# A change to a kernel

A Trainium2 kernel in Tile for eight cores. Each change is traced through the code before it is run; then its result is given, and at the end why.

## The inputs

From the reference program:

~~~python
D_MODEL = 2048
BATCH = 1
SEQ = 256
DEPTH = 1
MLSTM_HEADS = 8
MLSTM_QK_DIM = 128
MLSTM_V_DIM = 256
MLSTM_QK_WIDTH = MLSTM_HEADS * MLSTM_QK_DIM
MLSTM_V_WIDTH = MLSTM_HEADS * MLSTM_V_DIM
CHUNK = 64
CONV_WIDTH = D_MODEL
CONV_GROUPS = 16
CONV_K = 3
EPS = 1e-6
SPLIT_WIDTHS = (
    MLSTM_QK_WIDTH, MLSTM_QK_WIDTH,
    MLSTM_V_WIDTH, MLSTM_V_WIDTH, MLSTM_V_WIDTH,
    MLSTM_HEADS, MLSTM_HEADS,
    CONV_WIDTH, CONV_WIDTH, CONV_WIDTH, CONV_WIDTH,
    D_MODEL, D_MODEL,
)
IN_WIDTH = sum(SPLIT_WIDTHS)
kernel_name = "hybrid_mlstm_shortconv_gated_block"
_drawn_inputs = setup_float32
def setup_float32(seed: int = 0) -> dict:
    key = jax.random.key(0)
    ks = jax.random.split(key, 16)
    d = D_MODEL
    nrm = jax.random.normal
    x = nrm(ks[0], (BATCH, SEQ, d), jnp.float32)
    c = nrm(ks[1], (BATCH, d), jnp.float32)
    norm1_w = 1.0 + 0.05 * nrm(ks[2], (DEPTH, d), jnp.float32)
    w_ada = 0.3 * d ** -0.5 * nrm(ks[3], (DEPTH, d, 3 * d), jnp.float32)
    b_ada = 0.02 * nrm(ks[4], (DEPTH, 3 * d), jnp.float32)
    w_in = d ** -0.5 * nrm(ks[5], (DEPTH, d, IN_WIDTH), jnp.float32)
    b_in = 0.02 * nrm(ks[6], (DEPTH, IN_WIDTH), jnp.float32)
    offs = _split_offsets()
    f_off = offs[6]
    b_in = b_in.at[:, f_off:f_off + MLSTM_HEADS].add(jnp.linspace(3.0, 6.0, MLSTM_HEADS, dtype=jnp.float32))
    conv_w = CONV_K ** -0.5 * nrm(ks[7], (DEPTH, CONV_K, CONV_WIDTH), jnp.float32)
    headnorm_w = 1.0 + 0.05 * nrm(ks[8], (DEPTH, MLSTM_V_WIDTH), jnp.float32)
    w_proj_a = MLSTM_V_WIDTH ** -0.5 * nrm(ks[9], (DEPTH, MLSTM_V_WIDTH, d), jnp.float32)
    w_proj_b = CONV_WIDTH ** -0.5 * nrm(ks[10], (DEPTH, CONV_WIDTH, d), jnp.float32)
    w_out = d ** -0.5 * nrm(ks[11], (DEPTH, d, d), jnp.float32)
    normf_w = 1.0 + 0.05 * nrm(ks[12], (d,), jnp.float32)
    return {"x": x, "c": c, "norm1_w": norm1_w, "w_ada": w_ada, "b_ada": b_ada,
            "w_in": w_in, "b_in": b_in, "conv_w": conv_w, "headnorm_w": headnorm_w,
            "w_proj_a": w_proj_a, "w_proj_b": w_proj_b, "w_out": w_out, "normf_w": normf_w}
def setup_float32(seed=0):
    import zlib
    import numpy as np
    out = dict(_drawn_inputs(seed))
    spreads = {}
    factors = {'norm1_w': 5.51, 'b_ada': 4.959, 'headnorm_w': 200.0}
    for name, (base, spread) in spreads.items():
        noise = np.random.default_rng([zlib.crc32(name.encode()), seed]).standard_normal(out[name].shape)
        drawn = base * np.exp(spread * noise) if base else spread * noise
        out[name] = __import__('jax').numpy.asarray(drawn.astype(out[name].dtype))
    for name, factor in factors.items():
        out[name] = (out[name] * factor).astype(out[name].dtype)
    return out
def setup_inputs():
    return {k: jnp.asarray(v).astype(jnp.bfloat16) for k, v in setup_float32(0).items()}
~~~

## The kernel

This version passes the check below.

~~~python
from concourse import mybir
import concourse.bass as bass
from concourse.libnrt import PhysicalAddress, get_dma_mask_from_physical, logical_to_physical_core_id
ALL = ("core_a", "core_b", "hbm")
ACT = mybir.ActivationFunctionType
OP = mybir.AluOpType
AX = mybir.AxisListType
BF = mybir.dt.bfloat16
F32 = mybir.dt.float32
ET = mybir.EngineType
D = 2048
S = 256
OQ, OK_, OV, OO, OZA, OI = 0, 1024, 2048, 4096, 6144, 8192
OU, OB, OC, OZB, OGA, OGB = 8208, 10256, 12304, 14352, 16400, 18448
EPS = 1e-6
def input_shard_spec():
    return {
        "x": (None, None, ALL),
        "norm1_w": (None, ALL),
        "conv_w": (None, None, ALL),
        "headnorm_w": (None, ALL),
        "w_proj_a": (None, None, ALL),
        "w_proj_b": (None, None, ALL),
        "w_out": (None, None, ALL),
        "normf_w": (ALL,),
    }
def kernel(tc, ins, outs):
    nc = tc.nc
    sb_ctx = tc.sbuf_pool(name="sb", bufs=1)
    ps_ctx = tc.psum_pool(name="ps", bufs=1)
    with sb_ctx as sb, ps_ctx as psp:
        with tc.manual_schedule():
            _body(tc, nc, sb, psp, ins, outs[0])
def _body(tc, nc, sb, psp, ins, out):
    def T(name, shape, dt=BF, tag=None):
        return sb.tile(shape, dt, name=name, tag=tag or name)
    def P(name, shape, dt=F32, tag=None, bufs=None):
        kw = {}
        if bufs:
            kw["bufs"] = bufs
        return psp.tile(shape, dt, name=name, tag=tag or name, **kw)
    x_d = ins["x"][0]
    win = ins["w_in"][0]
    b_in = ins["b_in"][0]
    wada = ins["w_ada"][0]
    SYNC = mybir.DependencyInfo(mybir.DependencyClass.Sync, mybir.DependencyReason.DATA)
    bulk = []
    def load(dst, src, after=None, limit=12288):
        d = nc.sync.dma_start(out=dst, in_=src)
        if after is None:
            ahead = dst.free_nbytes()
            for prev, n in reversed(bulk):
                ahead += n
                if ahead > limit:
                    after = prev
                    break
        if after is not None:
            tc.add_manual_dep(d.ins, after.ins.name, SYNC, reason="bulk load order")
        bulk.append((d, dst.free_nbytes()))
        return d
    x_sb = T("x_sb", [128, 2, 256])
    rows1 = T("rows1", [64, 128])
    rows0 = T("rows0", [2, 128])
    wif = T("wif", [128, 2, 16])
    dum = T("dum", [128, 2], F32)
    identf = T("identf", [128, 128], F32)
    nc.gpsimd.memset(identf[:], 0.0)
    nc.gpsimd.affine_select(out=identf[:], in_=identf[:], pattern=[[-1, 128]], compare_op=OP.not_equal,
                            fill=1.0, base=0, channel_multiplier=1)
    ident = T("ident", [128, 128])
    nc.gpsimd.tensor_copy(ident[:], identf[:])
    nc.scalar.dma_start(out=x_sb[:], in_=x_d.rearrange("(b p) c -> p b c", p=128))
    nc.scalar.dma_start(out=rows1[0:16, :], in_=ins["c"][0].rearrange("(j p) -> j p", p=128))
    nc.scalar.dma_start(out=rows1[16:64, :], in_=ins["b_ada"][0].rearrange("(j p) -> j p", p=128))
    nc.scalar.dma_start(out=rows0[:], in_=ins["norm1_w"][0].rearrange("(j p) -> j p", p=128))
    warmt = T("warmt", [128, 128])
    nc.vector.memset(warmt[:], 0.0)
    nc.vector.memset(dum[:], 0.0)
    nc.scalar.activation(dum[:, 0:1], dum[:, 1:2], ACT.Silu)
    pid = nc.sync.partition_id()
    odd = pid % 2
    def cols(src, off, width, k0, kn):
        return src[k0 * 128:(k0 + kn) * 128, bass.ds(pid * width + off, width)].rearrange("(k p) c -> p k c", p=128)
    wa = [T("wa%d" % i, [128, 16, 256], tag="wa%d" % i) for i in range(2)]
    for i in (1, 0):
        for k0, kn in ((0, 4), (4, 4), (8, 4), (12, 4)):
            load(wa[i][:, k0:k0 + kn, :], cols(wada, i * 2048, 256, k0, kn), limit=8192)
    wv = T("wv", [128, 2, 8, 272])
    def load_v(j, starts, after=None):
        for r0 in starts:
            load(wv[:, j, r0:r0 + 4, 0:256],
                 win[:, bass.ds(pid * 256 + OV, 256)].rearrange("(r j p) c -> j p r c", j=2, p=128)[j][:, r0:r0 + 4, :],
                 after=after, limit=8192)
    load_v(0, (0, 4))
    load_v(1, (0,))
    def wload(name, off, width=256, n=2, tag=None):
        t = T(name, [128, 16, width], tag=tag)
        kk = 16 // n
        for i in range(n):
            load(t[:, i * kk:(i + 1) * kk, :], cols(win, off, width, i * kk, kk))
        return t
    rows2 = T("rows2", [24, 128])
    bvo = T("bvo", [128, 528])
    nfw = T("nfw", [128, 256])
    ssxall = T("ssxall", [128, 8, 2], F32)
    hT = [T("hT%d" % j, [128, 8, 256]) for j in range(2)]
    hball = T("hball", [128, 8, 512])
    haall = T("haall", [128, 8, 512])
    mall0 = T("mall0", [128, 8, 2, 128])
    mall1 = [T("mall1%d" % j, [128, 8, 128]) for j in range(2)]
    wifall = T("wifall", [128, 8, 32])
    qkr = T("qkr", [128, 3, 256])
    zall = [T("zall%d" % b, [128, 8, 256]) for b in range(2)]
    ssall = [T("ssall%d" % b, [128, 8, 2 + b], F32) for b in range(2)]
    shared = [ssxall, *hT, hball, haall, mall0, *mall1, wifall, qkr, *zall, *ssall]
    with tc.collective(replica_groups=[list(range(8))], shared_outs=[t[:] for t in shared],
                       sems=len(shared) + 2) as cc:
        sems = list(cc.sems)
        def allgather(dst, src, pat="R p f -> S p R f"):
            s = sems.pop(0)
            inc = cc.remote_dma_broadcast_einops(dst[:], src, remote_sem=s, repeat=pat)
            cc.wait_inc(s, inc, acquire=[dst[:]])
        def allgather_parts(dst, src, parts, sem, inc=0):
            for c0, c1 in parts:
                inc += cc.remote_dma_broadcast_einops(dst[:, :, c0:c1], src[:, c0:c1], remote_sem=sem,
                                                      repeat="R p f -> S p R f")
            return inc
        def swap_heads(t):
            s = sems.pop(0)
            for arm in tc.SwitchCoreId([ET.Pool], n=128):
                rank = arm.logical % 8
                me, it = (logical_to_physical_core_id(arm.logical - rank + r, arm.node_id_4) for r in (rank, rank ^ 1))
                pa = PhysicalAddress.from_phys(it, node_id=arm.node_id_4)
                cc.remote_dma(t[:, 2, :], t[:, 1 - rank % 2, :], remote_sem=s, pid=pa.pnc, routing_id=pa.rid,
                              dma_engine_mask=get_dma_mask_from_physical(me, it))
                cc.wait_inc(s, get_dma_mask_from_physical(it, me).bit_count(), acquire=[t[:, 2, :]])
        pid_act = nc.scalar.partition_id()
        pid_pool = nc.gpsimd.partition_id()
        pid_dve = nc.vector.partition_id()
        odd_dve = pid_dve % 2
        zero4 = T("zero4", [128, 64])
        nc.vector.memset(zero4[:], 0.0)
        neghalf = T("neghalf", [128, 2], F32)
        nc.vector.memset(neghalf[:], -0.5)
        epsc = T("epsc", [128, 1], F32)
        nc.vector.memset(epsc[:], EPS)
        onesf = T("onesf", [128, 128], F32)
        nc.vector.memset(onesf[:], 1.0)
        onesb = T("onesb", [128, 128])
        nc.vector.memset(onesb[:], 1.0)
        nc.scalar.dma_start(out=wif[:],
                            in_=win[bass.ds(pid_act * 256, 256), OI:OI + 16].rearrange("(j p) c -> p j c", p=128))
        warm = P("warm", [128, 128], tag="warm", bufs=1)
        def warmup(n):
            for _ in range(n):
                nc.tensor.matmul(warm[:], lhsT=warmt[:], rhs=warmt[:], start=True, stop=True)
        ssx = T("ssx", [128, 2], F32)
        junk = T("junk", [128, 2, 256])
        nc.vector.scalar_tensor_tensor(out=junk[:, 0, :], in0=x_sb[:, 0, :], scalar=1.0, in1=x_sb[:, 0, :], op0=OP.mult,
                                       op1=OP.mult, accum_out=ssx[:, 0:1])
        nc.scalar.activation(junk[:, 1, :], x_sb[:, 1, :], ACT.Square, accum_out=ssx[:, 1:2])
        allgather(ssxall, ssx[:])
        warmup(14)
        crp = P("crp", [128, 64], BF, tag="tp", bufs=2)
        nc.tensor.transpose(crp[:], rows1[:], ident[0:64, 0:64])
        csil = T("csil", [128, 16])
        nc.scalar.activation(csil[:], crp[:, 0:16], ACT.Silu)
        ncol = T("ncol", [128, 8], F32)
        nc.vector.tensor_copy(ncol[:, 0:6].rearrange("p (i j) -> p i j", i=3),
                              crp[:, 16:64].rearrange("p (i j) -> p i j", i=3)[:, :, bass.ds(pid_dve * 2, 2)])
        nc.vector.tensor_scalar(out=ncol[:, 2:4], in0=ncol[:, 2:4], scalar1=1.0, scalar2=None, op0=OP.add)
        modp = P("modp", [128, 4, 16], tag="small", bufs=1)
        def modmm(i, k0, kn, last=False):
            for k in range(k0, k0 + kn):
                for j in range(2):
                    nc.tensor.matmul(modp[:, 2 * i + j, :], lhsT=wa[i][:, k, j * 128:(j + 1) * 128],
                                     rhs=csil[:, k:k + 1].to_broadcast([128, 16]), start=False,
                                     stop=(last and k == 15 and j == 1), skip_group_check=True)
        nc.tensor.matmul(modp[:].rearrange("p a b -> p (a b)"), lhsT=ident[:], rhs=zero4[:], start=True, stop=False,
                         skip_group_check=True)
        rstd = T("rstd", [128, 2], F32)
        nc.vector.tensor_reduce(out=rstd[:], in_=ssxall[:].rearrange("p r b -> p b r"), axis=AX.X, op=OP.add)
        nc.vector.tensor_scalar(out=rstd[:], in0=rstd[:], scalar1=1.0 / D, scalar2=EPS, op0=OP.mult, op1=OP.add)
        nc.gpsimd.tensor_tensor(out=rstd[:], in0=rstd[:], in1=neghalf[:], op=OP.pow)
        allgather(wifall, wif[:].rearrange("p j c -> p (j c)"))
        nc.gpsimd.dma_start(out=rows2[14:16, :],
                            in_=b_in[bass.ds((pid_pool % 2) * (OK_ - OQ) + (pid_pool // 2) * 256 + OQ, 256)]
                            .rearrange("(j p) -> j p", p=128))
        for j in range(2):
            nc.gpsimd.dma_start(
                out=rows2[j * 6:(j + 1) * 6, :],
                in_=b_in[OU:].rearrange("(s c) -> s c", c=2048)[:, bass.ds(pid_pool * 256 + j * 128, 128)])
        nc.gpsimd.dma_start(out=rows2[12:14, :],
                            in_=b_in[bass.ds(pid_pool * 256 + OZA, 256)].rearrange("(j p) -> j p", p=128))
        nc.gpsimd.dma_start(out=rows2[16:22, :], in_=ins["conv_w"][0].rearrange("k (j p) -> (k j) p", p=128))
        nc.gpsimd.dma_start(out=rows2[22:24, :], in_=ins["headnorm_w"][0].rearrange("(j p) -> j p", p=128))
        xs = T("xs", [128, 2, 256])
        warmup(6)
        modmm(1, 0, 4)
        warmup(3)
        modmm(1, 4, 4)
        warmup(4)
        modmm(1, 8, 4)
        nrp = P("nrp", [128, 2], BF, tag="tp", bufs=2)
        nc.tensor.transpose(nrp[:], rows0[:], ident[0:2, 0:2])
        nc.vector.tensor_copy(ncol[:, 6:8], nrp[:])
        warmup(4)
        modmm(1, 12, 4)
        warmup(5)
        modmm(0, 0, 4)
        for b in range(2):
            nc.vector.tensor_scalar(out=xs[:, b, :], in0=x_sb[:, b, :], scalar1=rstd[:, b:b + 1], scalar2=None,
                                    op0=OP.mult)
        xtp = P("xtp", [128, 2, 256], BF, tag="acc", bufs=4)
        for j in range(2):
            for b in range(2):
                nc.tensor.transpose(xtp[:, j, b * 128:(b + 1) * 128], xs[:, b, j * 128:(j + 1) * 128], ident[:])
        xTn = T("xTn", [128, 2, 256], F32)
        for j in range(2):
            nc.vector.tensor_scalar(out=xTn[:, j, :], in0=xtp[:, j, :], scalar1=ncol[:, 6 + j:7 + j], scalar2=None,
                                    op0=OP.mult)
        modmm(0, 4, 4)
        warmup(5)
        modmm(0, 8, 4)
        warmup(5)
        modmm(0, 12, 4, last=True)
        warmup(30)
        mods = T("mods", [128, 4], F32)
        hown = T("hown", [128, 2, 256])
        modl = nc.vector.tensor_add(mods[:], modp[:, :, 0], ncol[:, 0:4])
        for b in range(2):
            nc.vector.tensor_scalar(out=hown[:, 0, b * 128:(b + 1) * 128], in0=xTn[:, 0, b * 128:(b + 1) * 128],
                                    scalar1=mods[:, 2:3], scalar2=mods[:, 0:1], op0=OP.mult, op1=OP.add)
        nc.scalar.activation(hown[:, 1, :], xTn[:, 1, :], ACT.Identity, bias=mods[:, 1:2], scale=mods[:, 3:4])
        for j in range(2):
            for b in range(2):
                allgather(hT[j][:, :, b * 128:(b + 1) * 128], hown[:, j, b * 128:(b + 1) * 128])
        umask = T("umask", [128, 256], F32)
        nc.gpsimd.memset(umask[:], 1.0)
        nc.gpsimd.affine_select(out=umask[:, 0:128], in_=umask[:, 0:128], pattern=[[1, 128]], compare_op=OP.is_ge,
                                fill=0.0, base=0, channel_multiplier=-1)
        umaskb = T("umaskb", [128, 256])
        nc.gpsimd.tensor_copy(umaskb[:], umask[:])
        for j in range(2):
            nc.gpsimd.tensor_copy(wv[:, j, :, 256:272], wifall[:, :, j * 16:(j + 1) * 16])
        load_v(1, (4,), after=modl)
        wo = T("wo", [128, 16, 256])
        for i in range(4):
            load(wo[:, i * 4:(i + 1) * 4, :], cols(win, OO, 256, i * 4, 4))
            if i == 1:
                nc.sync.dma_start(out=bvo[:, 256:272], in_=b_in[OI:OI + 16].partition_broadcast(128))
                nc.sync.dma_start(out=bvo[:, 0:256], in_=b_in[bass.ds(pid * 256 + OV, 256)].partition_broadcast(128))
        nc.sync.dma_start(out=bvo[:, 272:528], in_=b_in[bass.ds(pid * 256 + OO, 256)].partition_broadcast(128))
        wu = wload("wu", OU, n=4)
        wqk = T("wqk", [128, 16, 256])
        qkoff = odd * (OK_ - OQ) + (pid // 2) * 256 + OQ
        for i in range(2):
            load(wqk[:, i * 8:(i + 1) * 8, :],
                 win[i * 1024:(i + 1) * 1024, bass.ds(qkoff, 256)].rearrange("(k p) c -> p k c", p=128))
        wc = wload("wc", OC)
        wb = wload("wb", OB)
        wzb = wload("wzb", OZB)
        wza = wload("wza", OZA)
        wga = wload("wga", OGA)
        wgb = wload("wgb", OGB)
        def pload(name, src, tag):
            t = T(name, [128, 16, 256], tag=tag)
            for i in range(2):
                load(t[:, i * 8:(i + 1) * 8, :], src[i * 1024:(i + 1) * 1024, :].rearrange("(k p) c -> p k c", p=128))
            return t
        wpb = pload("wpb", ins["w_proj_b"][0], "wpb")
        wpa = pload("wpa", ins["w_proj_a"][0], "wa0")
        wag = T("wag", [128, 16, 256], tag="wa1")
        for i in range(2):
            load(wag[:, i * 8:(i + 1) * 8, :], cols(wada, 4096, 256, i * 8, 8))
        nc.sync.dma_start(out=nfw[:], in_=ins["normf_w"][:].partition_broadcast(128))
        wot = T("wot", [128, 2, 8, 256])
        for j in range(2):
            load(wot[:, j], ins["w_out"][0].rearrange("(r j p) c -> j p r c", j=2, p=128)[j])
        def bias(s, j):
            return cols2[:, j * 6 + s:j * 6 + s + 1]
        vps = [P("vps%d" % b, [128, 272], tag="acc", bufs=4) for b in range(2)]
        for j in range(2):
            for b in range(2):
                for r in range(8):
                    nc.tensor.matmul(vps[b][:], lhsT=hT[j][:, r, b * 128:(b + 1) * 128], rhs=wv[:, j, r, :],
                                     start=(j == 0 and r == 0), stop=(j == 1 and r == 7))
        vsb = T("vsb", [128, 2, 258])
        gi = T("gi", [128, 2, 16], F32)
        nc.vector.memset(vsb[:, :, 256:258], 1.0)
        for b in range(2):
            nc.vector.tensor_add(gi[:, b, :], vps[b][:, 256:272], bvo[:, 256:272])
            nc.vector.tensor_add(vsb[:, b, 0:256], vps[b][:, 0:256], bvo[:, 0:256])
        r2p = P("r2p", [128, 24], BF, tag="tp", bufs=2)
        nc.tensor.transpose(r2p[:], rows2[:], ident[0:24, 0:24])
        cols2 = T("cols2", [128, 24], F32)
        nc.vector.tensor_copy(cols2[:], r2p[:])
        gl = T("gl", [128, 2, 2], F32)
        fp = T("fp", [128, 2], F32)
        ghl = T("ghl", [128, 2, 2, 2])
        li = gl[:, 0, :]
        nc.vector.tensor_copy(fp[:], gi[:, :, bass.ds(pid_dve + 8, 1)].rearrange("p b o -> p (b o)"))
        nc.vector.tensor_copy(li, gi[:, :, bass.ds(pid_dve, 1)].rearrange("p b o -> p (b o)"))
        nc.scalar.activation(gl[:, 1, :], fp[:], ACT.Softplus, scale=-1.0)
        nc.vector.tensor_copy(ghl[:, 0], gl[:])
        nc.vector.tensor_sub(ghl[:, 1], gl[:], ghl[:, 0])
        def section(w, name, between=None):
            ps = P(name, [128, 2, 256], tag="acc", bufs=4)
            for j in range(2):
                if j and between:
                    between()
                for k in range(16):
                    nc.tensor.matmul(ps[:, j, :], lhsT=w[:, k, j * 128:(j + 1) * 128], rhs=hT[k % 2][:, k // 2, :],
                                     start=(k == 0), stop=(k == 15))
            return ps
        ops = [P("ops%d" % b, [128, 256], tag="acc", bufs=4) for b in range(2)]
        for k in range(16):
            for b in range(2):
                nc.tensor.matmul(ops[b][:], lhsT=hT[k % 2][:, k // 2, b * 128:(b + 1) * 128], rhs=wo[:, k, :],
                                 start=(k == 0), stop=(k == 15))
        aps = P("aps", [128, 256], tag="small", bufs=1)
        for t in range(2):
            terms = [(0, t, ident[:])] + [(1, u, umaskb[:, (t - u) * 128:(t - u + 1) * 128]) for u in range(t + 1)]
            terms = [(g, b, m, p) for g, b, m in terms for p in range(2)]
            for i, (g, b, m, p) in enumerate(terms):
                nc.tensor.matmul(aps[:, t * 128:(t + 1) * 128], lhsT=ghl[:, p, g, b:b + 1].to_broadcast([128, 128]),
                                 rhs=m, start=(i == 0), stop=(i == len(terms) - 1))
        osig = T("osig", [128, 2, 256], F32)
        for b in range(2):
            nc.vector.tensor_add(osig[:, b, :], ops[b][:], bvo[:, 272:528])
        nc.scalar.activation(osig[:], osig[:], ACT.Sigmoid)
        abc = T("abc", [128, 256], F32)
        nc.vector.tensor_copy(abc[:], aps[:])
        mbc = T("mbc", [128, 256], F32)
        nc.vector.tensor_tensor_scan(out=mbc[:], data0=abc[:], data1=abc[:], initial=0.0, op0=OP.max, op1=OP.max)
        acol = T("acol", [128, 2], F32)
        mcol = T("mcol", [128, 2], F32)
        jk2 = T("jk2", [128, 256], F32)
        jk = T("jk", [128, 4, 128], F32)
        for b in range(2):
            nc.vector.scalar_tensor_tensor(out=jk[:, b, :], in0=abc[:, b * 128:(b + 1) * 128], scalar=1.0, in1=identf[:],
                                           op0=OP.mult, op1=OP.mult, accum_out=acol[:, b:b + 1])
            nc.vector.scalar_tensor_tensor(out=jk[:, 2 + b, :], in0=mbc[:, b * 128:(b + 1) * 128], scalar=1.0,
                                           in1=identf[:], op0=OP.mult, op1=OP.mult, accum_out=mcol[:, b:b + 1])
        wx = T("wx", [128, 384], F32)
        nc.vector.tensor_scalar(out=wx[:, 0:256], in0=mbc[:], scalar1=acol[:, 0:1], scalar2=0.0, op0=OP.subtract,
                                op1=OP.max)
        nc.vector.tensor_scalar(out=wx[:, 256:384], in0=mbc[:, 128:256], scalar1=acol[:, 1:2], scalar2=0.0,
                                op0=OP.subtract, op1=OP.max)
        nc.scalar.activation(wx[:], wx[:], ACT.Exp, scale=-1.0)
        for c0, c1 in ((0, 256), (256, 384)):
            nc.vector.scalar_tensor_tensor(out=wx[:, c0:c1], in0=wx[:, c0:c1], scalar=128.0 ** -0.5,
                                           in1=umask[:, 0:c1 - c0], op0=OP.mult, op1=OP.mult)
        flo = T("flo", [128, 2], F32)
        nc.vector.tensor_sub(flo[:], acol[:], li)
        nc.vector.tensor_sub(flo[:], flo[:], mcol[:])
        nc.scalar.activation(flo[:], flo[:], ACT.Exp)
        ups = section(wu, "ups")
        usb = T("usb", [128, 2, 256], F32)
        for j in range(2):
            nc.scalar.activation(usb[:, j, :], ups[:, j, :], ACT.Identity, bias=bias(0, j))
        qkp = section(wqk, "qkp")
        for j in range(2):
            nc.vector.tensor_scalar(out=qkr[:, j, :], in0=qkp[:, j, :], scalar1=cols2[:, 14 + j:15 + j], scalar2=None,
                                    op0=OP.add)
        swap_heads(qkr)
        cps = section(wc, "cps")
        cu = T("cu", [128, 2, 258], F32)
        nc.gpsimd.memset(cu[:, :, 0:2], 0.0)
        cv = T("cv", [128, 2, 256], F32)
        for j in range(2):
            nc.vector.scalar_tensor_tensor(out=cu[:, j, 2:258], in0=cps[:, j, :], scalar=bias(2, j), in1=usb[:, j, :],
                                           op0=OP.add, op1=OP.mult)
            def cw(i, j=j):
                return cols2[:, 16 + i * 2 + j:17 + i * 2 + j]
            nc.vector.tensor_scalar(out=cv[:, j, :], in0=cu[:, j, 2:258], scalar1=cw(2), scalar2=None, op0=OP.mult)
            for i in range(2):
                nc.vector.scalar_tensor_tensor(out=cv[:, j, :], in0=cu[:, j, i:i + 256], scalar=cw(i), in1=cv[:, j, :],
                                               op0=OP.mult, op1=OP.add)
        bps = section(wb, "bps")
        qT = T("qT", [128, 256])
        kT = T("kT", [128, 256])
        nc.vector.tensor_copy(qT[:], qkr[:, bass.ds(odd_dve * 2, 1), :].rearrange("p o t -> p (o t)"))
        nc.vector.tensor_copy(kT[:], qkr[:, bass.ds(2 - odd_dve, 1), :].rearrange("p o t -> p (o t)"))
        stp = P("stp", [128, 384], tag="acc", bufs=4)
        nc.tensor.matmul(stp[:, 0:256], lhsT=kT[:, 0:128], rhs=qT[:], start=True, stop=True)
        nc.tensor.matmul(stp[:, 256:384], lhsT=kT[:, 128:256], rhs=qT[:, 128:256], start=True, stop=True)
        pT = T("pT", [128, 384])
        nc.vector.tensor_mul(pT[:], stp[:], wx[:])
        for j in range(2):
            nc.vector.scalar_tensor_tensor(out=cv[:, j, :], in0=bps[:, j, :], scalar=bias(1, j), in1=cv[:, j, :],
                                           op0=OP.add, op1=OP.mult)
        nump = [P("nump%d" % b, [128, 257], tag="acc", bufs=4) for b in range(2)]
        def numerator():
            nc.tensor.matmul(nump[0][:], lhsT=pT[:, 0:128], rhs=vsb[:, 0, 0:257], start=True, stop=True)
            nc.tensor.matmul(nump[1][:], lhsT=pT[:, 128:256], rhs=vsb[:, 0, 0:257], start=True, stop=False)
            nc.tensor.matmul(nump[1][:], lhsT=pT[:, 256:384], rhs=vsb[:, 1, 0:257], start=False, stop=True)
        zbp = section(wzb, "zbp", numerator)
        dn = T("dn", [128, 2], F32)
        hs = T("hs", [128, 2, 256], F32, tag="hs")
        hss = T("hss", [128, 2], F32)
        hsn = T("hsn", [128, 2, 256])
        for b in range(2):
            nc.scalar.activation(dn[:, b:b + 1], nump[b][:, 256:257], ACT.Abs)
        nc.vector.tensor_max(dn[:], dn[:], flo[:])
        nc.vector.reciprocal(dn[:], dn[:])
        for b in range(2):
            nc.vector.scalar_tensor_tensor(out=hs[:, b, :], in0=nump[b][:, 0:256], scalar=dn[:, b:b + 1],
                                           in1=osig[:, b, :], op0=OP.mult, op1=OP.mult)
            nc.scalar.activation(jk2[:], hs[:, b, :], ACT.Square, accum_out=hss[:, b:b + 1])
        nc.vector.tensor_scalar(out=hss[:], in0=hss[:], scalar1=1.0 / 256, scalar2=EPS, op0=OP.mult, op1=OP.add)
        hrs = T("hrs", [128, 2], F32)
        nc.gpsimd.tensor_tensor(out=hrs[:], in0=hss[:], in1=neghalf[:], op=OP.pow)
        for b in range(2):
            nc.vector.tensor_scalar(out=hsn[:, b, :], in0=hs[:, b, :], scalar1=hrs[:, b:b + 1], scalar2=None,
                                    op0=OP.mult)
        szb = T("szb", [128, 2, 256], F32, tag="usb")
        hbs = T("hbs", [128, 512])
        for j in range(2):
            nc.scalar.activation(szb[:, j, :], zbp[:, j, :], ACT.Silu, bias=bias(3, j))
        nc.vector.tensor_mul(hbs[:], cv[:].rearrange("p j t -> p (j t)"), szb[:].rearrange("p j t -> p (j t)"))
        allgather(hball, hbs[:])
        zap = section(wza, "zap")
        sza = T("sza", [128, 2, 256], F32)
        for j in range(2):
            nc.scalar.activation(sza[:, j, :], zap[:, j, :], ACT.Silu, bias=cols2[:, 12 + j:13 + j])
        htp = P("htp", [128, 2, 256], BF, tag="tp", bufs=2)
        for b in range(2):
            for j in range(2):
                nc.tensor.transpose(htp[:, j, b * 128:(b + 1) * 128], hsn[:, b, j * 128:(j + 1) * 128], ident[:])
        has = T("has", [128, 512])
        for j in range(2):
            nc.vector.scalar_tensor_tensor(out=has[:, j * 256:(j + 1) * 256], in0=htp[:, j, :],
                                           scalar=cols2[:, 22 + j:23 + j], in1=sza[:, j, :], op0=OP.mult, op1=OP.mult)
        allgather(haall, has[:])
        gap = section(wga, "gap")
        sga = T("sga", [128, 2, 256], F32)
        for j in range(2):
            nc.scalar.activation(sga[:, j, :], gap[:, j, :], ACT.Sigmoid, bias=bias(4, j))
        gbp = section(wgb, "gbp")
        sgb = T("sgb", [128, 2, 256], F32)
        for j in range(2):
            nc.scalar.activation(sgb[:, j, :], gbp[:, j, :], ACT.Sigmoid, bias=bias(5, j))
        nc.scalar.activation(dum[:, 1:2], sgb[:, 1, 255:256], ACT.Sqrt)
        gate = T("gate", [128, 256])
        ms = [T("ms%d" % b, [128, 2, 128]) for b in range(2)]
        def ymul(y, b, j):
            w, h, g = (wpb, hball, sgb) if y == "yb" else (wpa, haall, sga)
            tb = slice(b * 128, (b + 1) * 128)
            yp = P(y, [128, 128], tag="acc", bufs=4)
            for k in range(16):
                c0 = (k % 2) * 256 + b * 128
                nc.tensor.matmul(yp[:], lhsT=w[:, k, j * 128:(j + 1) * 128], rhs=h[:, k // 2, c0:c0 + 128],
                                 start=(k == 0), stop=(k == 15))
            nc.vector.tensor_mul(g[:, j, tb], yp[:], g[:, j, tb])
            if y == "ya":
                nc.vector.tensor_add(ms[b][:, j, :], sga[:, j, tb], sgb[:, j, tb])
        def gate_wot(j, h):
            hc = slice(h * 128, (h + 1) * 128)
            nc.vector.tensor_mul(wot[:, j, :, hc], wot[:, j, :, hc],
                                 gate[:, hc].unsqueeze(1).to_broadcast([128, 8, 128]))
        ymul("yb", 0, 0)
        ymul("yb", 0, 1)
        ymul("yb", 1, 0)
        ymul("ya", 0, 0)
        gp = P("gp", [128, 2], tag="small", bufs=1)
        for j in range(2):
            for k in range(16):
                nc.tensor.matmul(gp[:, j:j + 1], lhsT=wag[:, k, j * 128:(j + 1) * 128], rhs=csil[:, k:k + 1],
                                 start=(k == 0), stop=(k == 15))
        gcol = T("gcol", [128, 2], F32)
        nc.vector.tensor_add(gcol[:], gp[:], ncol[:, 4:6])
        dg = T("dg", [128, 2, 128])
        for j in range(2):
            nc.vector.tensor_scalar(out=dg[:, j, :], in0=identf[:], scalar1=gcol[:, j:j + 1], scalar2=None, op0=OP.mult)
        ymul("ya", 0, 1)
        gbc = P("gbc", [128, 256], tag="small", bufs=1)
        nc.tensor.matmul(gbc[:], lhsT=onesb[:], rhs=dg[:].rearrange("p j c -> p (j c)"), start=True, stop=True)
        allgather(mall0, ms[0][:], "R p j f -> S p R j f")
        nc.vector.tensor_copy(gate[:], gbc[:])
        gate_wot(0, 0)
        ymul("yb", 1, 1)
        gate_wot(1, 0)
        ymul("ya", 1, 0)
        allgather(mall1[0], ms[1][:, 0, :])
        gate_wot(0, 1)
        ymul("ya", 1, 1)
        allgather(mall1[1], ms[1][:, 1, :])
        gate_wot(1, 1)
        zs = [T("zs%d" % b, [128, 256]) for b in range(2)]
        zss = [T("zss%d" % b, [128, 2 + b], F32) for b in range(2)]
        fss = T("fss", [128, 2], F32)
        frs = T("frs", [128, 2], F32)
        osb = T("osb", [128, 2, D])
        def project(b, i, c0, c1):
            op = P("op", [128, c1 - c0], tag="acc", bufs=4)
            nc.tensor.matmul(op[:], lhsT=ident[:], rhs=x_sb[:, b, c0:c1], start=True, stop=False)
            for j in range(2):
                for r in range(8):
                    m = mall1[j][:, r, :] if b else mall0[:, r, j, :]
                    nc.tensor.matmul(op[:], lhsT=m, rhs=wot[:, j, r, c0:c1], start=False, stop=(j == 1 and r == 7))
            nc.scalar.activation(jk2[:, c0:c1], op[:], ACT.Square, accum_out=zss[b][:, i:i + 1])
            nc.vector.tensor_mul(zs[b][:, c0:c1], op[:], nfw[:, c0:c1])
        def total(b):
            nc.vector.tensor_reduce(out=fss[:, b:b + 1], in_=ssall[b][:].rearrange("p r o -> p (r o)"),
                                    axis=AX.X, op=OP.add)
        def root(b):
            nc.scalar.activation(fss[:, b:b + 1], fss[:, b:b + 1], ACT.Sqrt, scale=1.0 / D, bias=epsc[:])
            nc.vector.reciprocal(frs[:, b:b + 1], fss[:, b:b + 1])
        def scaled(b, c0, c1):
            nc.vector.tensor_scalar(out=osb[:, b, c0:c1], in0=zall[b][:].rearrange("p r f -> p (r f)")[:, c0:c1],
                                    scalar1=frs[:, b:b + 1], scalar2=None, op0=OP.mult)
        def scaled_act(b, c0, c1):
            nc.scalar.activation(osb[:, b, c0:c1], zall[b][:].rearrange("p r f -> p (r f)")[:, c0:c1], ACT.Copy,
                                 scale=frs[:, b:b + 1])
        def store(b, c0, c1):
            nc.sync.dma_start(out=out[0, b * 128:(b + 1) * 128, c0:c1], in_=osb[:, b, c0:c1])
        zsem = [sems.pop(0) for _ in range(2)]
        project(0, 0, 0, 128)
        inc0 = allgather_parts(zall[0], zs[0], [(0, 128)], zsem[0])
        project(0, 1, 128, 256)
        allgather(ssall[0], zss[0][:])
        inc0 = allgather_parts(zall[0], zs[0], [(128, 256)], zsem[0], inc0)
        cc.wait_inc(zsem[0], inc0, acquire=[zall[0][:]])
        total(0)
        project(1, 0, 0, 128)
        inc1 = allgather_parts(zall[1], zs[1], [(0, 128)], zsem[1])
        root(0)
        project(1, 1, 128, 192)
        scaled(0, 0, 512)
        scaled(0, 512, 1024)
        store(0, 0, 1024)
        project(1, 2, 192, 256)
        allgather(ssall[1], zss[1][:])
        inc1 = allgather_parts(zall[1], zs[1], [(128, 192), (192, 256)], zsem[1], inc1)
        cc.wait_inc(zsem[1], inc1, acquire=[zall[1][:]])
        scaled(0, 1024, 1664)
        scaled_act(0, 1664, 2048)
        store(0, 1024, 2048)
        total(1)
        root(1)
        scaled(1, 0, 512)
        store(1, 0, 512)
        scaled_act(1, 1536, 2048)
        scaled(1, 512, 1536)
        store(1, 512, 2048)
~~~

## The check

Each version is built for the chip and then run in the instruction-level simulator with its race detector on. The run must end, and the outputs must be finite and agree with the reference within bounds. A version can fail by a data race, a semaphore race, a deadlock, NaN or inf, wrong values, a read of memory that it has not written, or a refusal by the build. The simulator fills memory that was never written with NaN and refuses most reads of bytes that still belong to an earlier tile. Tile gives a tile its slot at its first write; tiles of one tag take their slots in the order in which the code first writes them, while other ready work may be reordered; a deadlock over slots is found when the kernel is built. The race detector takes semaphore waits and drains, with what follows from them, as order. Queue order serves between TensorE's matmuls and transposes, except in the row-tile case below; on another engine it does not order a compute instruction's write after an earlier compute instruction's read, whatever the distance. It also counts as data races, when nothing orders them, two engines on one PSUM bank and 32-partition quadrant, reads included; two matmuls from different row tiles of one tiling mode into one bank and quadrant; and two Pool instructions in which different Q7 cores both read or both write the same 16 partitions, the cores being counted from each operand's start partition. A wait on an engine's compute instruction covers its earlier compute instructions. Most reads of SBUF or PSUM bytes last written under another tensor's name are refused, padding included.

## Change 1, to the kernel above

~~~diff
--- before.py
+++ after.py
@@ -100,8 +100,9 @@
             load(t[:, i * kk:(i + 1) * kk, :], cols(win, off, width, i * kk, kk))
         return t
     rows2 = T("rows2", [24, 128])
-    bvo = T("bvo", [128, 528])
-    nfw = T("nfw", [128, 256])
+    brow = T("brow", [1, 1040])
+    bvo = T("bvo", [128, 1040])
+    nfw = bvo[:, 528:784]
     ssxall = T("ssxall", [128, 8, 2], F32)
     hT = [T("hT%d" % j, [128, 8, 256]) for j in range(2)]
     hball = T("hball", [128, 8, 512])
@@ -163,8 +164,14 @@
         warmup(14)
         crp = P("crp", [128, 64], BF, tag="tp", bufs=2)
         nc.tensor.transpose(crp[:], rows1[:], ident[0:64, 0:64])
+        csilf = T("csilf", [128, 16], F32)
+        nc.scalar.activation(csilf[:], crp[:, 0:16], ACT.Silu)
         csil = T("csil", [128, 16])
-        nc.scalar.activation(csil[:], crp[:, 0:16], ACT.Silu)
+        nc.vector.tensor_copy(csil[:], csilf[:])
+        for c0, c1, src in ((0, 256, b_in[bass.ds(pid_act * 256 + OV, 256)]), (256, 272, b_in[OI:OI + 16]),
+                            (272, 528, b_in[bass.ds(pid_act * 256 + OO, 256)]), (528, 784, ins["normf_w"][:]),
+                            (784, 1040, ins["b_ada"][0, bass.ds(pid_act * 256 + 4096, 256)])):
+            nc.scalar.dma_start(out=brow[:, c0:c1], in_=src.rearrange("(o c) -> o c", o=1))
         ncol = T("ncol", [128, 8], F32)
         nc.vector.tensor_copy(ncol[:, 0:6].rearrange("p (i j) -> p i j", i=3),
                               crp[:, 16:64].rearrange("p (i j) -> p i j", i=3)[:, :, bass.ds(pid_dve * 2, 2)])
@@ -224,7 +231,11 @@
         modmm(0, 8, 4)
         warmup(5)
         modmm(0, 12, 4, last=True)
-        warmup(30)
+        bps3 = [P("bias%d" % i, [128, c1 - c0], tag="acc", bufs=4)
+                for i, (c0, c1) in enumerate(((0, 272), (272, 784), (784, 1040)))]
+        for t, (c0, c1) in zip(bps3, ((0, 272), (272, 784), (784, 1040))):
+            nc.tensor.matmul(t[:], lhsT=onesb[0:1, :], rhs=brow[:, c0:c1], start=True, stop=True)
+        warmup(24)
         mods = T("mods", [128, 4], F32)
         hown = T("hown", [128, 2, 256])
         modl = nc.vector.tensor_add(mods[:], modp[:, :, 0], ncol[:, 0:4])
@@ -232,6 +243,8 @@
             nc.vector.tensor_scalar(out=hown[:, 0, b * 128:(b + 1) * 128], in0=xTn[:, 0, b * 128:(b + 1) * 128],
                                     scalar1=mods[:, 2:3], scalar2=mods[:, 0:1], op0=OP.mult, op1=OP.add)
         nc.scalar.activation(hown[:, 1, :], xTn[:, 1, :], ACT.Identity, bias=mods[:, 1:2], scale=mods[:, 3:4])
+        for t, (c0, c1) in zip(bps3, ((0, 272), (272, 784), (784, 1040))):
+            nc.scalar.copy(bvo[:, c0:c1], t[:])
         for j in range(2):
             for b in range(2):
                 allgather(hT[j][:, :, b * 128:(b + 1) * 128], hown[:, j, b * 128:(b + 1) * 128])
@@ -244,13 +257,7 @@
         for j in range(2):
             nc.gpsimd.tensor_copy(wv[:, j, :, 256:272], wifall[:, :, j * 16:(j + 1) * 16])
         load_v(1, (4,), after=modl)
-        wo = T("wo", [128, 16, 256])
-        for i in range(4):
-            load(wo[:, i * 4:(i + 1) * 4, :], cols(win, OO, 256, i * 4, 4))
-            if i == 1:
-                nc.sync.dma_start(out=bvo[:, 256:272], in_=b_in[OI:OI + 16].partition_broadcast(128))
-                nc.sync.dma_start(out=bvo[:, 0:256], in_=b_in[bass.ds(pid * 256 + OV, 256)].partition_broadcast(128))
-        nc.sync.dma_start(out=bvo[:, 272:528], in_=b_in[bass.ds(pid * 256 + OO, 256)].partition_broadcast(128))
+        wo = wload("wo", OO, n=4)
         wu = wload("wu", OU, n=4)
         wqk = T("wqk", [128, 16, 256])
         qkoff = odd * (OK_ - OQ) + (pid // 2) * 256 + OQ
@@ -268,12 +275,11 @@
             for i in range(2):
                 load(t[:, i * 8:(i + 1) * 8, :], src[i * 1024:(i + 1) * 1024, :].rearrange("(k p) c -> p k c", p=128))
             return t
-        wpb = pload("wpb", ins["w_proj_b"][0], "wpb")
-        wpa = pload("wpa", ins["w_proj_a"][0], "wa0")
         wag = T("wag", [128, 16, 256], tag="wa1")
         for i in range(2):
             load(wag[:, i * 8:(i + 1) * 8, :], cols(wada, 4096, 256, i * 8, 8))
-        nc.sync.dma_start(out=nfw[:], in_=ins["normf_w"][:].partition_broadcast(128))
+        wpb = pload("wpb", ins["w_proj_b"][0], "wpb")
+        wpa = pload("wpa", ins["w_proj_a"][0], "wa0")
         wot = T("wot", [128, 2, 8, 256])
         for j in range(2):
             load(wot[:, j], ins["w_out"][0].rearrange("(r j p) c -> j p r c", j=2, p=128)[j])
@@ -433,6 +439,12 @@
             nc.vector.scalar_tensor_tensor(out=has[:, j * 256:(j + 1) * 256], in0=htp[:, j, :],
                                            scalar=cols2[:, 22 + j:23 + j], in1=sza[:, j, :], op0=OP.mult, op1=OP.mult)
         allgather(haall, has[:])
+        gacc = T("gacc", [128, 256], F32)
+        gaccb = T("gaccb", [128, 256])
+        nc.vector.tensor_scalar(out=gacc[:], in0=wag[:, 0, :], scalar1=csilf[:, 0:1], scalar2=None, op0=OP.mult)
+        for k in range(1, 16):
+            nc.vector.scalar_tensor_tensor(out=(gaccb if k == 15 else gacc)[:], in0=wag[:, k, :], scalar=csilf[:, k:k + 1],
+                                           in1=gacc[:], op0=OP.mult, op1=OP.add)
         gap = section(wga, "gap")
         sga = T("sga", [128, 2, 256], F32)
         for j in range(2):
@@ -455,6 +467,9 @@
             nc.vector.tensor_mul(g[:, j, tb], yp[:], g[:, j, tb])
             if y == "ya":
                 nc.vector.tensor_add(ms[b][:, j, :], sga[:, j, tb], sgb[:, j, tb])
+        gbc = P("gbc", [128, 256], tag="small", bufs=1)
+        nc.tensor.matmul(gbc[:], lhsT=onesb[:], rhs=gaccb[:], start=True, stop=True)
+        nc.vector.tensor_add(gate[:], gbc[:], bvo[:, 784:1040])
         def gate_wot(j, h):
             hc = slice(h * 128, (h + 1) * 128)
             nc.vector.tensor_mul(wot[:, j, :, hc], wot[:, j, :, hc],
@@ -463,21 +478,8 @@
         ymul("yb", 0, 1)
         ymul("yb", 1, 0)
         ymul("ya", 0, 0)
-        gp = P("gp", [128, 2], tag="small", bufs=1)
-        for j in range(2):
-            for k in range(16):
-                nc.tensor.matmul(gp[:, j:j + 1], lhsT=wag[:, k, j * 128:(j + 1) * 128], rhs=csil[:, k:k + 1],
-                                 start=(k == 0), stop=(k == 15))
-        gcol = T("gcol", [128, 2], F32)
-        nc.vector.tensor_add(gcol[:], gp[:], ncol[:, 4:6])
-        dg = T("dg", [128, 2, 128])
-        for j in range(2):
-            nc.vector.tensor_scalar(out=dg[:, j, :], in0=identf[:], scalar1=gcol[:, j:j + 1], scalar2=None, op0=OP.mult)
         ymul("ya", 0, 1)
-        gbc = P("gbc", [128, 256], tag="small", bufs=1)
-        nc.tensor.matmul(gbc[:], lhsT=onesb[:], rhs=dg[:].rearrange("p j c -> p (j c)"), start=True, stop=True)
         allgather(mall0, ms[0][:], "R p j f -> S p R j f")
-        nc.vector.tensor_copy(gate[:], gbc[:])
         gate_wot(0, 0)
         ymul("yb", 1, 1)
         gate_wot(1, 0)
~~~

### Trace

1. Hunks in order.
 - Declarations: `brow` [1, 1040] is new, `bvo` grows from 528 to 1040 columns, and `nfw` becomes a view of `bvo`.
 - After `crp`: `csilf` in F32, `csil` as a VectorE cast, and five ACT-queue DMAs into `brow`.
 - Before `mods`: three PSUM tiles `bias0..2` of tag "acc", one K=1 matmul each, and `warmup(24)` for 30.
 - After `hown`: three ScalarE copies into `bvo`.
 - `wo` goes through `wload`, and three broadcast DMAs go.
 - `wag` (tag wa1) is loaded before `wpb` and `wpa`, and the `nfw` DMA goes.
 - After `allgather(haall...)`: `gacc` and `gaccb`, 16 VectorE instructions.
 - `gbc` and `gate` move before the `ymul` calls; `gp`, `gcol`, `dg` go.

2. Who writes `bvo`? The columns are 0:272 (v and gates), 272:528 (o), 528:784 (`normf_w`), 784:1040 (`b_ada` from 4096 + pid*256). The DMAs into `brow` use the same bounds, and their widths are 256, 16, 256, 256, 256, total 1040. The copies take 0:272, 272:784, 784:1040, so no column is left out. The first reader is `gi`, `vps[b][:, 256:272] + bvo[:, 256:272]`, written later than the copies. `nfw[:, c0:c1]` in `project` slices the view within 256 columns.

3. Are the K=1 matmuls legal? `lhsT=onesb[0:1, :]` is [1, 128] and `rhs=brow[:, c0:c1]` is [1, n], both from partition 0. The output is [128, n]. The largest n is 512, and 512 * 4 = 2048 bytes is exactly one bank. `start=True, stop=True` clears and overwrites. The product 1.0 * bf16 is exact, so the later bf16 copy gives back the input value. `onesb` is set by VectorE before. Only row tile 0 is used by these, one bank each, so no two row tiles meet in a bank.

4. PSUM slots. Tags: tp 2, small 1, acc 4, warm 1, total 8 banks, as before. Order in "acc": `xtp` slot 0, `bias0` 1, `bias1` 2, `bias2` 3, `vps0` 0, `vps1` 1. `vps1` needs the ScalarE copy of `bias0`. That copy stands after the `hown` activation and needs only its matmul. The first allgather is written after it and the copy does not depend on `vps`, so there is no cycle. Later, `ops0` takes slot 2 and `ops1` slot 3, after the other two copies.

5. Tag "small": `modp`, `aps`, `gbc`. `aps` is last read by the copy to `abc`, long before `gbc`. `gp` is gone, and `gbc` is allocated once. No later tile needs the slot.

6. The moved `wag`. Its slot is that of `wa[1]`, last read by `modmm(1, 12, 4)`. The load waits for those matmuls, and they precede `modmm(0, ...)`, so nothing behind `wag` is needed to free it. `wpa` takes wa0 after `modmm(0, 12, 4)`. For the moved loads the `bulk` chain only names earlier DMAs. It makes no cycle.

7. The gate arithmetic. `gacc = wag[:, 0] * csilf[0]`, then k = 1..14 accumulate in place in F32, and k = 15 writes `gaccb`. At k=7, `in1=gacc` equals the output at the same addresses, element by element. The scalar `csilf[:, k:k+1]` is F32, written by ScalarE, and its dependence is tracked. Summing over 128 partitions with `onesb` gives every column's dot product on all partitions, and `bvo[:, 784:1040]` adds the bias. Previously `gcol` on the diagonal gave the same in bf16. The rounding of partial sums to bf16 is of the same order, so values stand.

8. Operands: `nc.scalar.copy` reads PSUM and writes SBUF, which is allowed. `scalar_tensor_tensor` has both tensor inputs in SBUF from partition 0. The `gate` addition has one PSUM input. The five DMAs on ACT are plain copies with no cast.

9. Does SBUF still hold everything? Both pools use `bufs=1` and each name has its own tag unless stated. Bytes per partition, padded to 32:
 - Weights of 8192: wa0, wa1, wo, wu, wqk, wc, wb, wzb, wza, wga, wgb, wpb, wot: 13 * 8192 = 106496.
 - `wv` 8704, sum 115200.
 - x_sb 1024, rows1 256, rows0 256, wif 64, dum 32, identf 512, ident 256, warmt 256, rows2 256: 2912, sum 118112.
 - bvo 1056, nfw 512: sum 119680.
 - ssxall 64, hT 8192, hball 8192, haall 8192, mall0 4096, mall1 4096, wifall 512, qkr 1536, zall 8192, ssall 160: 43232, sum 162912.
 - zero4 128, neghalf 32, epsc 32, onesf 512, onesb 256, ssx 32, junk 1024, csil 32, ncol 32, rstd 32: 2112, sum 165024.
 - xs 1024, xTn 2048, mods 32, hown 1024, umask 1024, umaskb 512: 5664, sum 170688.
 - vsb 1056, gi 128, cols2 96, gl, fp, ghl 96: sum 172064.
 - osig 2048, abc 1024, mbc 1024, acol, mcol 64, jk2 1024, jk 2048, wx 1536, flo 32: 8800, sum 180864.
 - usb 2048, cu 2080, cv 2048, qT, kT 1024, pT 768: 7968, sum 188832.
 - dn, hss, hrs 96, hs 2048, hsn 1024: sum 192000.
 - hbs 1024, sza 2048, has 1024, sga, sgb 4096: sum 200192.
 - gcol 32, dg 512, gate 512, ms 1024: sum 202272.
 - zs 1024, zss 64, fss, frs 64, osb 8192: sum 211616.

10. The Trainium skill's page "SBUF — State Buffer" gives 224 KiB less 16 KiB of DMA-descriptor scratch, about 208 KiB = 212992. The earlier version fits with 1376 bytes left.

11. The change adds brow 2080 (one partition, but a column range is taken on all), bvo 1024, csilf 64, gacc 1024, gaccb 512, total 4704. It frees nfw 512, gcol 32, dg 512, total 1056. Net +3648, giving 215264, which is 2272 above 212992. Can padding explain that away? It accounts for well under 1 KiB in all, so the total stays above. `szb` already shares usb, and `wpa` and `wag` already share wa0 and wa1.

12. Weighing: data flow, PSUM slots, ordering and arithmetic all close. The space total does not: the pool needs 2272 bytes more than 208 KiB, and that is met at the build before anything runs. The one doubt is that the limit is stated as approximate. The forecast is that the build refuses the kernel for lack of SBUF.

Verdict before the run: the build refuses it (chance of passing: 23 in 100).

### Result

The version was refused by the build.

~~~text
ValueError: Not enough space for pool "sb" with 210.21875 kb per partition, max_allocated=0 in MemoryType.SB. There was 207.8740234375 kb per partition left
Pool allocated at kernel.py:37
~~~

## Trying a fix

Steps 11 and 12 found this: their 215264 bytes are the message's 210.21875 kb. The 207.8740234375 kb left are 212863 bytes, so 2401 must go. `brow` and `gacc` can share the slots of `cu` and `abc`, whose lifetimes are disjoint from theirs.

~~~diff
--- before.py
+++ after.py
@@ -101,5 +101,5 @@
         return t
     rows2 = T("rows2", [24, 128])
-    brow = T("brow", [1, 1040])
+    brow = T("brow", [1, 1040], tag="cu")
     bvo = T("bvo", [128, 1040])
     nfw = bvo[:, 528:784]
@@ -440,5 +440,5 @@
                                            scalar=cols2[:, 22 + j:23 + j], in1=sza[:, j, :], op0=OP.mult, op1=OP.mult)
         allgather(haall, has[:])
-        gacc = T("gacc", [128, 256], F32)
+        gacc = T("gacc", [128, 256], F32, tag="abc")
         gaccb = T("gaccb", [128, 256])
         nc.vector.tensor_scalar(out=gacc[:], in0=wag[:, 0, :], scalar1=csilf[:, 0:1], scalar2=None, op0=OP.mult)
~~~

`cu` pads from 2064 to 2080 bytes, the size of `brow`, and `abc` and `gacc` both take 1024. The total becomes 212160 bytes, 703 under the limit. The `bias` matmuls read `brow` long before the memset of `cu`, and `abc` is last read before `gacc` starts, so neither wait closes a cycle. `cu` is fully written before it is read. The remaining risk is a fault in the moved gate or bias code that the refusal hid. Chance of passing: 85 in 100.

The patched version passed the check.

The patched version passes: the pool fits, and no fault in the bias or gate code shows. It was not run on a chip. The patch cures the shortage and keeps every part of the change. It gives up separate bytes, so `cu` now waits for the last reader of `brow`, and `gacc` for that of `abc`. No run tested either shared tag alone, though 2080 or 1024 bytes by itself would leave the pool too large.

## Why change 1 failed

In a `bufs=1` pool every tag takes its padded bytes on all partitions, so the one-partition `brow` costs its full width. The builder's space check sets the exact limit; the Trainium skill's page "SBUF — State Buffer" gives it as about 208 KiB. Before the change the kernel needed 211616 bytes, and only the 1247 bytes left over protected it.

On a chip. The build refuses this version, so no program exists and nothing reaches a chip.

The trace in hindsight. The forecast was right, by the right cause. Steps 9 to 11 decided it, and their total is the builder's to the byte.
Step 10's "1376 bytes left" is false against the builder's limit: 212863 less 211616 is 1247.
Step 11's "2272 above 212992", repeated in step 12, should be 2401 above 212863. The page's figure was approximate, and 212992 is 129 bytes too high.
Step 4's "The first allgather is written after it" is false as worded: those of `ssxall` and `wifall` stand before the copies. Those of `hT`, which feed `vps`, are the first to stand after them. Its conclusion that there is no cycle does not rest on this.
The result settles the doubt in step 12 over the limit. The refusal tested none of the ordering, PSUM and arithmetic steps; the patched version keeps those lines and passes, so no second fault shows.

To carry over. When a change adds tiles under new tags to a nearly full `bufs=1` pool, add up every tag's padded bytes, counting a one-partition tile at its full column width, and leave room for a real limit slightly below 208 KiB.
